# A change to a kernel

A Trainium2 kernel in raw Bass. Each change is traced through the code before it is run; then its result is given, and at the end why.

## The inputs

From the reference program:

~~~python
D_MODEL = 1024
BATCH = 1
SEQ = 512
DEPTH = 2
DEC_BATCH = 1
DEC_SEQ = 64
PAST_LEN = 512
CHUNK = 64
Q_BLOCK = 128
N_AB_LAYERS = (DEPTH + 1) // 2
N_MLA_LAYERS = DEPTH // 2
HEAD_DIM = 64
FOX_HEADS = 8
SB_HEADS = 8
FOX_W = FOX_HEADS * HEAD_DIM
SB_W = SB_HEADS * HEAD_DIM
AB_IN = 3 * FOX_W + FOX_HEADS + 3 * SB_W
AB_MIX = FOX_W + SB_W
FORGET_BIAS_INIT = 3.0
MLA_HEADS = 16
QK_NOPE = 64
QK_ROPE = 32
V_DIM = 64
Q_LORA = 384
KV_LORA = 256
MLA_DOWN = Q_LORA + KV_LORA + QK_ROPE
ROPE_BASE = 10000.0
N_GROUPS = 4
EXPERTS_PER_GROUP = 8
TOP_K_IN_GROUP = 2
EXPERT_HIDDEN = 256
DEEPNORM_ALPHA = (2 * DEPTH) ** 0.25
DEEPNORM_BETA = (8 * DEPTH) ** -0.25
LN_EPS = 1e-5
RMS_EPS = 1e-6
NEG_INF = -1e30
kernel_name = 'hybrid_fox_stickbreak_mla_hmoe_stream_step'
~~~

The reference program's inputs, by name, type and shape:

~~~text
x_prompt: float32 [1, 512, 1024]
x_sample: float32 [1, 64, 1024]
cache_fox_k: float32 [1, 1, 512, 8, 64]
cache_fox_v: float32 [1, 1, 512, 8, 64]
cache_fox_logf: float32 [1, 1, 512, 8]
cache_sb_k: float32 [1, 1, 512, 8, 64]
cache_sb_v: float32 [1, 1, 512, 8, 64]
cache_mla_ckv: float32 [1, 1, 512, 256]
cache_mla_krope: float32 [1, 1, 512, 32]
ab_w_in: float32 [1, 1024, 3080]
ab_b_forget: float32 [1, 8]
ab_w_out: float32 [1, 1024, 1024]
mla_w_down: float32 [1, 1024, 672]
mla_g_q: float32 [1, 384]
mla_g_kv: float32 [1, 256]
mla_w_uq: float32 [1, 384, 1536]
mla_w_ukv: float32 [1, 256, 2048]
mla_w_out: float32 [1, 1024, 1024]
moe_w_group: float32 [2, 1024, 4]
moe_b_group: float32 [2, 4]
moe_w_router: float32 [2, 4, 1024, 8]
moe_b_router: float32 [2, 4, 8]
moe_w_gate: float32 [2, 4, 8, 1024, 256]
moe_w_up: float32 [2, 4, 8, 1024, 256]
moe_w_down: float32 [2, 4, 8, 256, 1024]
ln_g: float32 [2, 2, 1024]
ln_b: float32 [2, 2, 1024]
~~~

## The kernel

This version passes the check below. Parts that the changes do not touch are left out, as marked.

~~~python
from contextlib import ExitStack
import concourse.bass as bass
from concourse import mybir
F32 = mybir.dt.float32
F32R = mybir.dt.float32r
I32 = mybir.dt.int32
U32 = mybir.dt.uint32
ALU = mybir.AluOpType
ACT = mybir.ActivationFunctionType
AX_X = mybir.AxisListType.X
P = 128
BANK = 512
D = 1024
J = D // P
SEQ, NEW, PAST = 512, 64, 512
T = SEQ + NEW
NT = 5
TP = NT * P
ROWS = [P, P, P, P, NEW]
# ... lines 20 to 22 left out
KEY_RANGE = [(0, P), (0, 2 * P), (0, 3 * P), (0, 4 * P), (SEQ, KEYS)]
# ... lines 24 to 30 left out
GROUPS, PER_GROUP, NE = 4, 8, 32
# ... lines 32 to 44 left out
LN_EPS, RMS_EPS = 1e-5, 1e-6
# ... lines 46 to 54 left out
def hold(eng, passed, *counts):
    for sem, count in counts:
        eng.wait_ge(sem, count)
    eng.sem_inc(passed, 1)
class Steps:
    def __init__(self, eng, sem, base=0, passed=None):
        self.eng, self.sem, self.base, self.n, self.passed = eng, sem, base, 0, passed
    def then(self, ins):
        self.n += 1
        ins.then_inc(self.sem, 1)
        self.eng.wait_ge(self.sem, self.base + self.n)
        if self.passed is not None:
            self.eng.sem_inc(self.passed, 1)
# ... lines 68 to 109 left out
        self.psum = ctx.enter_context(nc.psum_tensor("psum", [P, 8, BANK], F32))
# ... lines 111 to 117 left out
        self.xT = sb("xT", [P, J, TP])
# ... lines 119 to 123 left out
        self.logits = sb("logits", [P, NT, GROUPS + NE])
        self.w_latent = mix_room[:].rearrange("p (j n) -> p j n", j=J)
        self.w_latent_in = ctx.enter_context(nc.semaphore("w_latent_in"))
        self.glog = sb("glog", [P, NT, 8])
        self.tri = sb("tri", [P, P])
        self.ones = sb("ones", [P, P])
# ... lines 130 to 153 left out
    nc.tensor.matmul(dst, r32(ah), r32(bh), start=first, stop=False)
    nc.tensor.matmul(dst, r32(ah), r32(bl), start=False, stop=False)
    return nc.tensor.matmul(dst, r32(al), r32(bh), start=False, stop=last)
def banks(k, first, count):
    return k.psum[:, first:first + count, :].rearrange("p b n -> p (b n)")
class Gates:
    def __init__(self, k):
        self.k, self.nc = k, k.nc
        sem = lambda n: new_signal(k, f"g_{n}")
        flat = lambda a: a.rearrange("p j n -> p (j n)")
        room_a, room_b = flat(k.w_gu[0][0]), flat(k.w_gu[1][0])
        self.logf, self.cum, self.ones = (room_a[0:HEADS, n * KEYS:(n + 1) * KEYS] for n in range(3))
# ... lines 166 to 168 left out
        at = 2 * T
# ... lines 170 to 180 left out
        self.xt_in = [sem(f"xt_in{n}") for n in range(4)]
        self.wf_in = sem("wf_in")
        self.f_in, self.filled, self.consts, self.z_ready, self.act_step, self.dve_step = (
            sem(n) for n in ("f_in", "filled", "consts", "z_ready", "act_step", "dve_step"))
        self.cum_out, self.out, self.tok_t, self.tok_e, self.cum_ready, self.x_hi_done, self.x_lo_done = (
            sem(n) for n in ("cum_out", "out", "tok_t", "tok_e", "cum_ready", "x_hi_done", "x_lo_done"))
        self.z = banks(k, 0, 2)[0:HEADS, 0:T]
        self.trans = banks(k, 2, 1)
    def load(self, sp):
        k = self.k
        sp.dma_start(self.wf, k.w_f).then_inc(self.wf_in, 16)
        for b in range(4):
            sp.dma_start(k.xT[:, 2 * b:2 * b + 2, 0:T], k.x_t[:, 2 * b:2 * b + 2, :]).then_inc(self.xt_in[b], 16)
# ... lines 194 to 198 left out
    def store(self, sp):
        k = self.k
        sp.wait_ge(self.cum_ready, 2)
        sp.dma_start(k.cum_d, self.cum).then_inc(self.cum_out, 16)
        sp.wait_ge(self.tok_e, 4)
        sp.dma_start(k.o_logf_p.rearrange("a b (t p) h -> p (a b t) h", p=P), self.tok[:, 0:4, :]).then_inc(self.out, 16)
        sp.dma_start(k.o_logf_s.rearrange("a b t h -> (a b t) h"), self.tok[0:NEW, 4, :]).then_inc(self.out, 16)
        sp.wait_ge(self.cum_out, 16)
        sp.wait_ge(self.out, 32)
    def fill(self, pool):
# ... lines 209 to 213 left out
        for n, (dst, value) in enumerate(((k.half[:], -0.5), (self.ones, 1.0), (k.cum_tok[NEW:P, 4, :], 0.0))):
            pool.wait_ge(self.filled, n + 2)
            pool.memset(dst, value).then_inc(self.filled, 1)
        pool.wait_ge(self.filled, 5)
        n = 0
        def step(ins):
            nonlocal n
            n += 1
            ins.then_inc(self.consts, 1)
            pool.wait_ge(self.consts, n)
        step(pool.memset(k.tri[:], 1.0))
        step(pool.affine_select(out=k.tri[:], in_=k.tri[:], compare_op=ALU.is_gt, fill=0.0, base=0, pattern=[[1, P]], channel_multiplier=-1))
        step(pool.memset(k.ones[:], 1.0))
        step(pool.iota(self.iota_i, [[1, P]], base=0, channel_multiplier=0))
        step(pool.tensor_copy(k.iota[:], self.iota_i))
        step(pool.tensor_scalar(k.blocks_at[:], k.iota[:, 1:1 + MORE], float(CB), None, ALU.mult))
        step(pool.iota(self.iota_i[:, 0:NE], [[0, NE // 4], [4, 4]], base=0, channel_multiplier=0))
        step(pool.tensor_copy(k.turn_of[:], self.iota_i[:, 0:NE]))
        step(pool.iota(self.id_i, [[T, 2], [P, NT]], base=1, channel_multiplier=1))
# ... lines 233 to 238 stand in the diff
        for j in range(J):
            if j % 2 == 0:
                pe.wait_ge(self.xt_in[j // 2], 16)
            nc.tensor.matmul(z[:, 0:SEQ], self.wf[:, j, :], k.xT[:, j, 0:SEQ], start=(j == 0), stop=(j == J - 1))
            last = nc.tensor.matmul(z[:, SEQ:T], self.wf[:, j, :], k.xT[:, j, SEQ:T], start=(j == 0), stop=(j == J - 1))
# ... lines 244 to 246 left out
    def turn(self, pe):
        pe.wait_ge(self.cum_ready, 2)
        for n, src in enumerate((self.logf, self.cum)):
            for t in range(NT):
                at = t * P if t < 4 else NEW_AT
                last = self.nc.tensor.transpose(self.trans[0:ROWS[t], (n * NT + t) * HEADS:(n * NT + t + 1) * HEADS],
                                                src[:, at:at + ROWS[t]], self.k.ident[0:HEADS, 0:HEADS])
        last.then_inc(self.tok_t, 1)
    def split_x_hi(self, act):
        for j in range(J):
            if j % 2 == 0:
                act.wait_ge(self.xt_in[j // 2], 16)
            split_hi(self.nc, self.k.x_hi[:, j, :], self.k.xT[:, j, 0:T]).then_inc(self.x_hi_done, 1)
    def logs(self, act):
        steps = Steps(act, self.act_step)
        act.wait_ge(self.z_ready, 1)
        act.wait_ge(self.f_in, 32)
        steps.then(self.nc.scalar.activation(self.t_abs, self.z, ACT.Abs, bias=self.bf))
        steps.then(self.nc.scalar.activation(self.t_exp, self.t_abs, ACT.Exp, scale=-1.0))
        self.nc.scalar.activation(self.t_ln, self.t_exp, ACT.Ln, bias=1.0).then_inc(self.act_step, 1)
    def split_x_lo(self, dve):
        for j in range(J):
            dve.wait_ge(self.x_hi_done, j + 1)
            split_lo(self.nc, self.k.x_lo[:, j, :], self.k.xT[:, j, 0:T], self.k.x_hi[:, j, :]).then_inc(self.x_lo_done, 1)
    def sums(self, dve):
        v, steps = self.nc.vector, Steps(dve, self.dve_step)
        logf, low, t_ln, cum, ones = self.logf, self.low, self.t_ln, self.cum, self.ones
# ... lines 274 to 281 left out
        v.tensor_tensor_scan(cum[:, 0:SEQ], ones[:, 0:SEQ], logf[:, 0:SEQ], 0.0, ALU.mult, ALU.add).then_inc(self.cum_ready, 1)
        v.tensor_tensor_scan(cum[:, SEQ:KEYS], ones[:, SEQ:KEYS], logf[:, SEQ:KEYS], 0.0, ALU.mult, ALU.add).then_inc(self.cum_ready, 1)
    def copy_turned(self, dve):
        dve.wait_ge(self.tok_t, 1)
        dve.wait_ge(self.filled, 5)
        for n, dst in enumerate((self.tok, self.k.cum_tok)):
            at = n * NT * HEADS
            self.nc.vector.tensor_copy(dst[:, 0:4, :], self.trans[:, at:at + 4 * HEADS].rearrange("p (t h) -> p t h", h=HEADS)).then_inc(self.tok_e, 1)
            self.nc.vector.tensor_copy(dst[0:NEW, 4, :], self.trans[0:NEW, at + 4 * HEADS:at + 5 * HEADS]).then_inc(self.tok_e, 1)
def unit_of(u):
    h, t = u % 2, u // 2
    lo, hi = KEY_RANGE[t]
    return h, t, ROWS[t], lo, hi - lo
# ... lines 295 to 297 left out
def attend(k, mla, m, gates=None):
# ... lines 299 to 301 left out
    with ExitStack() as c:
        sb = lambda n, s, d=F32: c.enter_context(nc.sbuf_tensor(f"{tag}_{n}", s, d))
        sem = lambda n: new_signal(k, f"{tag}_{n}")
# ... lines 305 to 340 left out
        s = {n: sem(n) for n in names.split()}
# ... lines 342 to 350 left out
        def room_free(sem, p, u):
            return (sem, UNITS * p + u - 3 if u >= 4 else UNITS * p)
# ... lines 353 to 375 left out
        with nc.Block() as block:
            @block.sync
            def _(sp):
# ... lines 379 to 387 left out
                def load_past(p, par, fox):
# ... lines 389 to 392 left out
                    if fox:
# ... lines 394 to 396 left out
                        for h in range(2):
                            sp.dma_start(cumk[par][h], k.cum_d[bass.ds(2 * fox_p + h, 1), :].to_broadcast([P, KEYS])).then_inc(s[f"cumk_in{par}"], 16)
# ... lines 399 to 446 left out
            def _(pe):
# ... lines 448 to 450 left out
                def project_ab(p, par, step):
                    n = "qkv".index(step[0])
                    if step[1] == "t":
                        banks_free(p, 4 if n == 1 else 7)
                        src = kT if n == 1 else vT
# ... lines 456 to 498 left out
                def scores(p, par, u):
                    h, t, rows, lo, width = unit_of(u)
# ... lines 501 to 608 left out
            def _(act):
# ... lines 610 to 613 left out
                copy = lambda dst, src, scale=1.0: nc.scalar.activation(dst, src, ACT.Copy, scale=scale)
                def copy_out(p, par, step):
# ... lines 616 to 631 left out
                    else:
                        b = int(step[1]) if step[1] != "t" else 0
                        at = slice(b * HT, (b + 1) * HT)
                        def q():
                            hi = q_hi[par]
                            copy(r32(hi[0][0:HD, at]), halves[0:HD, b, :], HD ** -0.5).then_inc(s["q_hi_done"], 1)
# ... lines 638 to 648 left out
                def twice(p, par):
# ... lines 650 to 652 left out
                    copy(r32(hi[1][0:HD, :]), hi[1][HD:P, :]).then_inc(s["q_twice"], 1)
                def keys(p, par):
                    hold(act, passed, (s["proj_dve"], STEPS * p + 4))
                    copy(r32(k_both[par][0][0:HD, 0:T]), kT[0:HD, :]).then_inc(s["k_hi_done"], 1)
                    copy(r32(k_both[par][1][HD:P, 0:T]), kT[HD:P, :]).then_inc(s["k_hi_done"], 1)
                def split(p, par, n):
                    used = STEPS * (p - 1) + (4, 7)[n] if n < 2 else STEPS * p + 2
                    waits = [] if isinstance(p, int) and p == 0 and n < 2 else [(s["projected"], used)]
                    hold(act, passed, (s[f"w{n}_in"], 16 * (p + 1)), *waits)
                    split_hi(nc, w_hi[(par + n) % 2][:], wp[n][:]).then_inc(s[f"hi{n}"], 1)
                def split_past(p, par):
                    hold(act, passed, (s["kp_in"], 16 * (p + 1)))
                    copy(r32(k_both[par][0][0:HD, PAST_AT:]), k_past[0:HD, :])
                    copy(r32(k_both[par][1][HD:P, PAST_AT:]), k_past[HD:P, :]).then_inc(s["kp_hi"], 1)
# ... lines 667 to 716 left out
            def _(dve):
                v = nc.vector
                if mla:
                    v.memset(q_tok[NEW:P, 4, :, :], 0.0).then_inc(s["zeroed"], 1)
# ... lines 721 to 726 left out
                for a in range(2):
                    v.memset(v_all[a][NEW:P, 8, :], 0.0).then_inc(s["zeroed"], 1)
# ... lines 729 to 732 left out
                def rotate(p):
# ... lines 734 to 736 left out
                    both = lambda a: a.unsqueeze(2).to_broadcast([P, NT, 2, half])
# ... lines 738 to 744 left out
                def copy_out(p, par, step):
# ... lines 746 to 767 left out
                    else:
                        b = int(step[1]) if step[1] != "t" else 0
                        at = slice(b * HT, (b + 1) * HT)
                        def q():
                            hi, lo = q_hi[par], q_lo[par]
# ... lines 773 to 790 left out
                def split(p, par, n):
                    hold(dve, passed, (s[f"hi{n}"], p + 1))
                    split_lo(nc, w_lo[(par + n) % 2][:], wp[n][:], w_hi[(par + n) % 2][:]).then_inc(s[f"lo{n}"], 1)
                def split_past(p, par):
                    hold(dve, passed, (s["kp_hi"], p + 1))
                    both = k_both[par]
                    split_lo(nc, both[0][HD:P, PAST_AT:], k_past[0:HD, :], both[0][0:HD, PAST_AT:])
                    split_lo(nc, both[1][0:HD, PAST_AT:], k_past[HD:P, :], both[1][HD:P, PAST_AT:]).then_inc(s["kp_lo"], 1)
                def keys(p, par):
                    both = k_both[par]
# ... lines 801 to 803 left out
                    split_lo(nc, both[1][0:HD, 0:T], kT[HD:P, :], both[1][HD:P, 0:T]).then_inc(s["k_lo_done"], 1)
                def logits(p, u, kind):
# ... lines 806 to 878 left out
            if not mla:
                @block.gpsimd
                def _(pool):
# ... lines 882 to 884 left out
                    def decay(p, par, u):
                        h, t, rows, lo, width = unit_of(u)
# ... lines 887 to 891 left out
                        steps.then(pool.tensor_scalar(at_unit(bias, u)[0:rows], cumk[par][h][0:rows, lo:lo + width], -1.0,
# ... lines 893 to 896 left out
                    def cut(p, u, room, src, fill, done):
                        _, t, rows, _, width = unit_of(u)
                        hold(pool, passed, (s[src], UNITS * p + u + 1))
# ... lines 900 to 912 left out
    row, at = k.w_gate_up[layer, bass.ds(expert, 1)].rearrange("a p n -> p (a n)"), 0
# ... lines 914 to 933 left out
class MixOut:
    def __init__(self, k, c, tag, layer, r):
        self.k, self.nc, self.layer, self.r = k, k.nc, layer, r
        sb = lambda n, s, d=F32: c.enter_context(k.nc.sbuf_tensor(f"{tag}_{n}", s, d))
        sem = lambda n: new_signal(k, f"{tag}_{n}")
# ... lines 939 to 944 left out
        at = 2 * D
        self.wr = small[:, at:at + J * (GROUPS + NE)].rearrange("p (j n) -> p j n", j=J)
        at += J * (GROUPS + NE)
        self.br = small[:, at:at + GROUPS + NE]
        self.stats, self.mv = sb("stats", [P, 2, 2, 6]), sb("mv", [P, 2, 4])
        self.neg_g, self.gate, self.gap, self.e_gap, self.den = (sb(n, [P, NT]) for n in "neg_g gate gap e_gap den".split())
        self.e_of, self.turn_f, self.rank, self.place = (sb(n, [P, 2, NT]) for n in "e_of turn_f rank place".split())
# ... lines 952 to 959 stand in the diff
        self.gmax_done, self.gap_done, self.gexp_done, self.egap_done, self.hot_done, self.ranked, self.listed, self.lists_done, self.tokens_ready = (
            sem(n) for n in "gmax_done gap_done gexp_done egap_done hot_done ranked listed lists_done tokens_ready".split())
        self.mixT = k.mix[:, :, :].rearrange("p t d -> p (t d)").rearrange("p (j q) -> p j q", j=J)
        self.xtr = banks(k, 2, 2)
        self.y = lambda t: banks(k, 4 + 2 * (t % 2), 2)
        self.lg = banks(k, 0, 1)
        self.cum = banks(k, 1, 1)[:, 0:(NT + 1) * NE]
        self.lists = banks(k, 0, 1)[0:CB, 256:256 + NE]
    def lend(self, xgT, hidT, row):
        flat = xgT.rearrange("p s j q -> p (s j q)")
        n = 2 * NT * CB
        self.hot_p = flat[:, 0:n].rearrange("p (c t q) -> p c t q", c=2, t=NT)
        self.hot_s = flat[:, n:n + 2 * NT * NE].rearrange("p (c t e) -> p c t e", c=2, t=NT)
        self.both = hidT.rearrange("p s j q -> p (s j q)")[:, 0:(NT + 1) * NE].rearrange("p (t e) -> p t e", t=NT + 1)
        at = 0
# ... lines 975 to 981 left out
        self.g_of, self.pen, self.elog = cut(NT), eights(cut(GROUPS * NT)), eights(cut(NE * NT))
        self.exp_g, self.eq = eights(cut(GROUPS * NT)), eights(cut(NE * NT))
        self.junk = cut(2 * NT * NE).rearrange("p (c t e) -> p c t e", c=2, t=NT)
    def sync(self, sp):
        k, layer = self.k, self.layer
        if layer == 0:
            sp.dma_start(k.x[:, 0:4, :], k.x_rows[0:SEQ, :].rearrange("(t p) d -> p t d", p=P)).then_inc(self.p_in, 16)
            sp.dma_start(k.x[0:NEW, 4, :], k.x_rows[SEQ:T, :]).then_inc(self.p_in, 16)
        sp.dma_start(self.g, k.ln_g[layer, 0:1, :].to_broadcast([P, D])).then_inc(self.p_in, 16)
        sp.dma_start(self.b, k.ln_b[layer, 0:1, :].to_broadcast([P, D])).then_inc(self.p_in, 16)
        sp.dma_start(self.wr, k.w_r[layer]).then_inc(self.p_in, 16)
        sp.dma_start(self.br, k.b_r[layer:layer + 1, :].to_broadcast([P, GROUPS + NE])).then_inc(self.p_in, 16)
        sp.wait_ge(self.w_lo_done, 2 * J)
        prefetch_gate_up(k, sp, layer, [0, 1])
        sp.wait_ge(self.y_ready, NT)
# ... lines 997 to 1000 left out
        sp.wait_ge(self.logit_done, NT)
        prefetch_gate_up(k, sp, layer, [5])
        prefetch_down(k, sp, layer, [4, 5])
    def tensor(self, pe):
        k, nc = self.k, self.nc
        def out_proj(t, first, last):
            if first == 0:
                pe.wait_ge(self.mixT_act, t + 1)
                pe.wait_ge(self.mixT_dve, t + 1)
                if t >= 2:
                    pe.wait_ge(self.y_read, t - 1)
            for n in range(first, last):
# ... lines 1013 to 1016 left out
                done = split_matmul(nc, self.y(t)[0:ROWS[t], h * BANK:(h + 1) * BANK], (part(self.mix_hi), part(self.mix_lo)),
                                    (self.w_hi[h][:, j, :], self.w_lo[h][:, j, :]), j == 0, j == J - 1)
            if last == 2 * J:
                done.then_inc(self.y_ready, 1)
        def turn_x(t):
            pe.wait_ge(self.x_ready, t + 1)
            if t:
                pe.wait_ge(self.xt_copied, t)
            for j in range(J):
                last = nc.tensor.transpose(self.xtr[:, j * P:j * P + ROWS[t]], k.x[0:ROWS[t], t, j * P:(j + 1) * P],
# ... lines 1027 to 1057 stand in the diff
                                            start=(t == 0 and c_ == 0), stop=(t == NT - 1 and c_ == 1))
            if b == NT:
                last.then_inc(self.lists_done, 1)
        for t in range(NT):
            out_proj(t, 0, 4)
            if t >= 2:
                logits(t - 2)
# ... lines 1065 to 1076 stand in the diff
        def copy(t, width):
            act.wait_ge(self.xt_ready, t + 1)
            nc.scalar.activation(k.xT[:, 0:width, t * P:t * P + ROWS[t]],
                                 self.xtr[:, 0:width * P].rearrange("p (j q) -> p j q", q=P)[:, :, 0:ROWS[t]],
                                 ACT.Copy).then_inc(self.xt_copied, 1)
        def copy_mix(t):
            if t >= 2:
                act.wait_ge(self.y_ready, t - 1)
            split_hi(nc, self.mix_hi[:, t % 2, :, 0:ROWS[t]], self.mixT[:, :, t * P:t * P + ROWS[t]]).then_inc(self.mixT_act, 1)
        def store(t):
            act.wait_ge(self.x_ready, t + 1)
# ... lines 1088 to 1092 left out
            for j in range(J):
                split_hi(nc, self.w_hi[h][:, j, :], self.w[h][:, j, :]).then_inc(self.w_hi_done, 1)
        for t in range(NT):
            if t + 2 < NT:
                copy_mix(t + 2)
            if t >= 1:
# ... lines 1099 to 1105 stand in the diff
                                        accum_out=self.gate[:, t:t + 1])
        last.then_inc(self.gexp_done, 1)
        act.wait_ge(self.gap_done, len(ROUTED))
        nc.scalar.activation(self.e_gap[:], self.gap[:], ACT.Exp).then_inc(self.egap_done, 1)
        nc.scalar.preload_act_table(ACT.Silu)
    def vector(self, dve):
        k, nc, v = self.k, self.nc, self.nc.vector
        steps = self.steps = Steps(dve, self.steps_s)
        e_of, rank, place, turn_f, flag, held = self.e_of, self.rank, self.place, self.turn_f, self.flag, self.held
        def copy_mix(t):
            dve.wait_ge(self.mixT_act, t + 1)
            if t >= 2:
                dve.wait_ge(self.y_ready, t - 1)
            split_lo(nc, self.mix_lo[:, t % 2, :, 0:ROWS[t]], self.mixT[:, :, t * P:t * P + ROWS[t]],
                     self.mix_hi[:, t % 2, :, 0:ROWS[t]]).then_inc(self.mixT_dve, 1)
        def add_norm(t):
            dve.wait_ge(self.y_ready, t + 1)
            x = k.x[0:ROWS[t], t, :]
            steps.then(v.scalar_tensor_tensor(x, x, ALPHA, self.y(t)[0:ROWS[t], :], ALU.mult, ALU.add))
# ... lines 1125 to 1132 stand in the diff
            for t in tiles:
                last = v.max(self.top_g[:, t, :], k.glog[:, t, :])
            steps.then(last)
            for t in tiles:
                last = v.max_index(self.idx_g[:, t, :], self.top_g[:, t, :], k.glog[:, t, :])
            steps.then(last)
            steps.then(v.tensor_copy(self.g_of[:, a:b], self.idx_g[:, a:b, 0]))
            for t in tiles:
                last = v.tensor_scalar(self.pen[:, t, :], k.iota[:, 0:GROUPS], self.g_of[:, t:t + 1], -1e30, ALU.not_equal, ALU.mult)
            steps.then(last)
            for t in tiles:
                last = v.tensor_tensor(self.elog[:, t, :].rearrange("p (g e) -> p g e", e=PER_GROUP),
                                       k.logits[:, t, GROUPS:].rearrange("p (g e) -> p g e", e=PER_GROUP),
                                       self.pen[:, t, :].unsqueeze(2).to_broadcast([P, GROUPS, PER_GROUP]), ALU.add)
            steps.then(last)
            for t in tiles:
                last = v.max(self.top_e[:, t, :], self.elog[:, t, :])
            steps.then(last)
            for t in tiles:
                last = v.max_index(self.idx_e[:, t, :], self.top_e[:, t, :], self.elog[:, t, :])
            steps.then(last)
            steps.then(v.tensor_copy(e_of[:, :, a:b].rearrange("p c t -> p t c"), self.idx_e[:, a:b, 0:2]))
            for t in tiles:
                last = v.tensor_scalar(self.eq[:, t, :], k.iota[:, 0:NE], e_of[:, 1, t:t + 1], None, ALU.is_equal)
            steps.then(last)
            for t in tiles:
                n = ROWS[t]
                last = v.scalar_tensor_tensor(self.both[0:n, t, :], k.iota[0:n, 0:NE], e_of[0:n, 0, t:t + 1], self.eq[0:n, t, :],
                                              ALU.is_equal, ALU.add)
            if last_tiles:
                last.then_inc(self.hot_done, 1)
            for t in tiles:
                v.tensor_scalar(self.neg_g[:, t:t + 1], self.top_g[:, t, 0:1], -1.0, None, ALU.mult).then_inc(self.gmax_done, 1)
            last = v.tensor_tensor(self.gap[:, a:b], self.top_e[:, a:b, 1], self.top_e[:, a:b, 0], ALU.subtract)
            if last_tiles:
                last.then_inc(self.gap_done, 1)
            for t in tiles:
                for c_ in range(2):
                    last = v.scalar_tensor_tensor(self.junk[:, c_, t, :], k.iota[:, 0:NE], e_of[:, c_, t:t + 1], k.turn_of[:],
                                                  ALU.is_equal, ALU.mult, accum_out=turn_f[:, c_, t:t + 1])
            steps.then(last)
        def seat(n):
            a, b = ROUTED[n]
            tiles = range(a, b)
            dve.wait_ge(self.ranked, n + 1)
            for t in tiles:
                for c_ in range(2):
                    last = v.scalar_tensor_tensor(self.junk[:, c_, t, :], k.iota[:, 0:NE], e_of[:, c_, t:t + 1],
                                                  self.cum[:, t * NE:(t + 1) * NE], ALU.is_equal, ALU.mult, accum_out=rank[:, c_, t:t + 1])
            steps.then(last)
            part = lambda x: x[:, :, a:b]
            v.scalar_tensor_tensor(part(held), part(rank), float(CB), part(k.slot_id), ALU.is_lt, ALU.mult)
# ... lines 1185 to 1191 stand in the diff
            last.then_inc(self.listed, 1)
        copy_mix(0)
        copy_mix(1)
        for h in range(2):
            for j in range(J):
                dve.wait_ge(self.w_hi_done, h * J + j + 1)
                split_lo(nc, self.w_lo[h][:, j, :], self.w[h][:, j, :], self.w_hi[h][:, j, :]).then_inc(self.w_lo_done, 1)
        dve.wait_ge(self.p_in, self.n_p)
        for t in range(NT):
            if t + 2 < NT:
                copy_mix(t + 2)
            if t >= 2:
                add_bias(t - 2)
            if t == NT - 1:
                dve.wait_ge(self.blank, 2)
# ... lines 1207 to 1220 stand in the diff
        steps.then(v.tensor_copy(self.count[:], self.cum[:, NT * NE:(NT + 1) * NE]))
    def gpsimd(self, pool):
        k = self.k
        pool.memset(k.xT[:, :, T:TP], 0.0).then_inc(self.pad, 1)
# ... lines 1225 to 1231 stand in the diff
    steps.then(v.tensor_scalar(tok, found, T + 0.5, -float(T), ALU.is_ge, ALU.mult))
    steps.then(v.tensor_tensor(tok, tok, far, ALU.add))
    v.scalar_tensor_tensor(tokens, found, -1.0, tok, ALU.add, ALU.add)
    v.scalar_tensor_tensor(slots, found, -1.0, far, ALU.add, ALU.add).then_inc(ready, 1)
def norm_tile(k, dve, steps, t, g, b, stats, mv, var_done, inv_done, x_ready, read=None):
    nc = k.nc
    r = ROWS[t]
    x = k.x[0:r, t, :]
    for h in range(2):
        last = nc.vector.bn_stats(stats[0:r, t % 2, h, :], x[:, h * BANK:(h + 1) * BANK])
# ... lines 1242 to 1255 stand in the diff
    def __init__(self, k, c, tag, r, m):
        self.k, self.nc, self.r, self.m = k, k.nc, r, m
        sb = lambda n, s, d=F32: c.enter_context(k.nc.sbuf_tensor(f"{tag}_{n}", s, d))
        self.nx = NB_TAB - NE
        self.extra, self.xend, self.xbase = (sb(n, [P, NE]) for n in "extra xend xbase".split())
        self.over, self.base = sb("over", [P, 2, NT]), sb("base", [P, 2, NT])
        self.room = sb("room", [P, 2 * 2 * (CB + self.nx)])
        self.far, self.tok, self.lst = (sb(n, [CB, self.nx]) for n in "far tok lst".split())
        self.hot_done, self.turned, self.ready, self.listed = (new_signal(k, f"{tag}_{n}") for n in "hot turned ready listed".split())
# ... lines 1265 to 1267 left out
        v, m, steps = self.nc.vector, self.m, self.m.steps
# ... lines 1269 to 1276 left out
    def counts(self, dve):
        k, v, steps = self.k, self.nc.vector, self.m.steps
        above = self.room[:, 0:NE * MORE].rearrange("p (e n) -> p e n", e=NE)
        steps.then(v.tensor_tensor(above, self.m.count[:].unsqueeze(2).to_broadcast([P, NE, MORE]),
                                   k.blocks_at[:].unsqueeze(1).to_broadcast([P, NE, MORE]), ALU.is_gt))
        steps.then(v.tensor_reduce(self.extra[:], above, AX_X, ALU.add))
        steps.then(v.tensor_tensor_scan(self.xend[:], k.ones[:, 0:NE], self.extra[:], float(NE), ALU.mult, ALU.add))
        steps.then(v.tensor_tensor(self.xbase[:], self.xend[:], self.extra[:], ALU.subtract))
    def bases(self, dve):
        k, v, m, steps = self.k, self.nc.vector, self.m, self.m.steps
# ... lines 1287 to 1293 left out
        steps.then(v.tensor_tensor(above, m.rank[:].rearrange("p c t -> p (c t)").unsqueeze(2).to_broadcast([P, 2 * NT, MORE]),
                                   k.blocks_at[:].unsqueeze(1).to_broadcast([P, 2 * NT, MORE]), ALU.is_ge))
        steps.then(v.tensor_reduce(self.over[:].rearrange("p c t -> p (c t)"), above, AX_X, ALU.add))
    def places(self, dve):
        v, m, steps, base, over = self.nc.vector, self.m, self.m.steps, self.base, self.over
# ... lines 1299 to 1307 left out
        k, v, steps, nx, r = self.k, self.nc.vector, self.m.steps, self.nx, self.r
# ... lines 1309 to 1311 left out
        at = nx * NE
        tab_f, at = row[:, at:at + NB_TAB], at + NB_TAB
        ended, at = row[:, at:at + nx // TRIP], at + nx // TRIP
# ... lines 1315 to 1325 left out
    def hot(self, dve, t):
# ... lines 1327 to 1331 left out
        last.then_inc(self.hot_done, 1)
    def turn(self, pe, t, bank):
        n = ROWS[t]
        pe.wait_ge(self.hot_done, t + 1)
# ... lines 1336 to 1349 left out
def mixture(k, tag, layer, r, combined):
    nc, passed = k.nc, k.passed
    with ExitStack() as c:
        lend_places(k, c, layer)
        sb = lambda n, s, d=F32: c.enter_context(nc.sbuf_tensor(f"{tag}_{n}", s, d))
        sem = lambda n: new_signal(k, f"{tag}_{n}")
# ... lines 1356 to 1368 left out
        x_in = [sem(f"x_in{n}") for n in range(XRING)]
        x_used = [sem(f"x_used{n}") for n in range(XRING)]
        gu_used = [sem(f"gu_used{n}") for n in range(DEEP)]
        y_out = [sem(f"y_out{n}") for n in range(YRING)]
        dn_used = [sem(f"dn_used{n}") for n in range(DEEP)]
        cleared = sem("cleared")
        xgT_ready, silu_ready, hid_ready, hid_turned, hidT_ready, y_act, y_dve, xi_done, yi_done = (
            sem(n) for n in "xgT_ready silu_ready hid_ready hid_turned hidT_ready y_act y_dve xi_done yi_done".split())
        gu = lambda s: banks(k, s, 1)
        y = lambda s: banks(k, 2 + s, 1)
        xtr = lambda s: banks(k, 4 + s, 1)
# ... lines 1380 to 1391 left out
        def since(sem, count):
            return [(sem, count)] if not isinstance(count, int) or count > 0 else []
# ... lines 1394 to 1402 left out
        rows_out = sem("rows_out")
    with ExitStack() as c:
        after = combined(c)
        with nc.Block() as block:
            @block.sync
            def _(sp):
# ... lines 1409 to 1432 left out
                sp.dma_start(r["g"], k.ln_g[layer, 1:2, :].to_broadcast([P, D])).then_inc(r["g_in"], 16)
                sp.dma_start(r["b"], k.ln_b[layer, 1:2, :].to_broadcast([P, D])).then_inc(r["g_in"], 16)
# ... lines 1435 to 1437 left out
            def _(pool):
# ... lines 1439 to 1461 left out
                pool.wait_ge(m.blank, 2)
# ... lines 1463 to 1522 left out
                def step(block, before, after):
                    up(*block, 0)
                    if before:
                        turn_hid(*before)
                    up(*block, 1)
                    if after:
                        turn_x(*after)
                    if before:
                        down(*before)
                    b = block[0]
                    if isinstance(b, int) and b - AT_LISTS in range(NT):
                        x.turn(pe, b - AT_LISTS, htr((b + 1) % 2))
# ... lines 1535 to 1540 left out
            def _(act):
# ... lines 1542 to 1546 left out
                def out(b, s, trip):
                    n, held = place(b, s, trip, YRING)
                    hold(act, passed, done(dn_used, b, s, trip, DEEP), *since(y_out[n], 16 * (held - 1)))
                    nc.scalar.activation(yo[n][:, 0:BANK], y(s)[0:CB, :], ACT.Copy).then_inc(y_act, 1)
                def step(block, before, after):
                    gate(*block)
                    if before:
                        out(*before)
                    t = block[0]
                    if isinstance(t, int) and t - 1 in range(NT):
                        tile = k.x[0:ROWS[t - 1], t - 1, :]
                        nc.scalar.activation(tile, tile, ACT.Copy, scale=ALPHA)
# ... lines 1559 to 1561 left out
            def _(dve):
                m.vector(dve)
                def copy_x(b, s, trip):
                    hold(dve, passed, done(x_used, b, s, trip, XRING))
                    nc.vector.tensor_copy(xgT[:, s, :, :].rearrange("p j q -> p (j q)"), xtr(s)).then_inc(xgT_ready, 1)
# ... lines 1567 to 1572 left out
                def out(b, s, trip):
                    n, held = place(b, s, trip, YRING)
                    hold(dve, passed, done(dn_used, b, s, trip, DEEP), *since(y_out[n], 16 * (held - 1)))
                    nc.vector.tensor_copy(yo[n][:, BANK:D], y(s)[CB:P, :]).then_inc(y_dve, 1)
                def step(block, before, after):
                    if before:
                        copy_h(*before)
                    if after:
                        copy_x(*after)
                    b = block[0] if isinstance(block[0], int) else FIRST
                    if b - AT_LISTS - 1 in range(NT):
                        x.take(dve, b - AT_LISTS - 1, htr(b % 2))
                    hidden(*block)
                    if before:
                        out(*before)
                    if b == 3:
                        x.weights(dve)
                    if b == 4:
                        x.counts(dve)
                    if b == 5:
                        x.bases(dve)
                    if b == 6:
                        x.places(dve)
                    if b == 7:
                        x.table(dve)
                    if b - AT_LISTS + 1 in range(NT):
                        x.hot(dve, b - AT_LISTS + 1)
                    if b == AT_LISTS + NT + 1:
                        x.lists(dve)
# ... lines 1602 to 1606 left out
def combine(k, c, tag, r, m=None):
# ... lines 1608 to 1610 left out
    sem = lambda n: new_signal(k, f"{tag}_{n}")
# ... lines 1612 to 1614 left out
    y_in = [[sem(f"y_in{c_}{t}") for t in range(NT)] for c_ in range(2)]
    steps_s, centre, centred, squares, inv, inv_step, x_ready, out_sem = (
        sem(n) for n in "step centre centred squares inv inv_step x_ready out".split())
    if m is not None:
# ... lines 1619 to 1624 left out
        xt_ready, xt_act, p_in, past_in, z_ready, squared, mean_done, inv_done, normed, turned, turned_q, turned_k, rot_step, filled = (
            sem(n) for n in ("xt_ready xt_act p_in past_in z_ready squared mean_done inv_done normed turned turned_q turned_k "
                             "rot_step filled").split())
        xtr = banks(k, 0, 2)
        z = lambda t: banks(k, 2 + 2 * (t % 2), 2)
        tr = banks(k, 6, 2)
    def sync(sp):
# ... lines 1632 to 1641 left out
        if m is None:
            for t in range(NT):
                sp.wait_ge(x_ready, t + 1)
                dst = k.o_y_p[0, t * P:(t + 1) * P, :] if t < 4 else k.o_y_s[0, :, :]
                sp.dma_start(dst, k.x[0:ROWS[t], t, :]).then_inc(out_sem, 16)
            sp.wait_ge(out_sem, 16 * NT)
            return
        sp.dma_start(gains[:, 0:Q_LORA], k.g_q.to_broadcast([P, Q_LORA])).then_inc(p_in, 16)
        sp.dma_start(gains[:, Q_LORA:], k.g_kv.to_broadcast([P, KV_LORA])).then_inc(p_in, 16)
        sp.dma_start(m["cos"][:], k.cos).then_inc(p_in, 16)
        sp.dma_start(m["sin"][:], k.sin).then_inc(p_in, 16)
# ... lines 1653 to 1659 left out
        sp.dma_start(k.o_ckv_s.rearrange("a b t c -> (a b t) c"), ckv[0:NEW, 4, :]).then_inc(m["latents_out"], 16)
        sp.dma_start(k.o_kr_p.rearrange("a b (t p) c -> p (a b t) c", p=P), kr[:, 0:4, :]).then_inc(m["latents_out"], 16)
        sp.dma_start(k.o_kr_s.rearrange("a b t c -> (a b t) c"), kr[0:NEW, 4, :]).then_inc(m["latents_out"], 16)
        sp.wait_ge(past_in, 80)
    def vector(dve):
        v = nc.vector
        steps = Steps(dve, steps_s)
# ... lines 1667 to 1678 left out
        def scale(t):
# ... lines 1680 to 1682 left out
            v.scalar_tensor_tensor(k.x[0:rows, t, :], ys[t][0:rows, 1, :], sums[0:rows, t, 3:4], b[0:rows, :], ALU.mult, ALU.add).then_inc(x_ready, 1)
# ... lines 1684 to 1691 left out
        def norm(t):
            rows = ROWS[t]
            if t == 0:
                dve.wait_ge(p_in, 64)
# ... lines 1696 to 1708 left out
            dve.wait_ge(inv_done, t + 1)
# ... lines 1710 to 1735 left out
    def gpsimd(pool):
        def inverse(t):
            rows = ROWS[t]
            pool.wait_ge(squares, t + 1)
            pool.tensor_scalar(sums[0:rows, t, 2:3], sums[0:rows, t, 2:3], 1.0 / D, LN_EPS, ALU.mult, ALU.add).then_inc(inv_step, 1)
            pool.wait_ge(inv_step, t + 1)
# ... lines 1742 to 1746 left out
        def inverse_latent(t):
            rows = ROWS[t]
            pool.wait_ge(mean_done, 2 * (t + 1))
            pool.tensor_tensor(ms[0:rows, t, 2:4], ms[0:rows, t, 0:2], k.half[0:rows, 0:1].to_broadcast([rows, 2]), ALU.pow).then_inc(inv_done, 1)
# ... lines 1751 to 1761 left out
    def scalar(act):
# ... lines 1763 to 1771 left out
        def copy_x(t):
            rows = ROWS[t]
            act.wait_ge(xt_ready, t + 1)
# ... lines 1775 to 1803 left out
    def tensor(pe):
        if m is None:
            return
        def turn_x(t):
            pe.wait_ge(x_ready, t + 1)
# ... lines 1809 to 1812 left out
            last.then_inc(xt_ready, 1)
# ... lines 1814 to 1825 left out
        def turn(t):
# ... lines 1827 to 1835 left out
            nc.tensor.transpose(tr[0:ROPE, BANK + 2 * P:BANK + 2 * P + rows], kr[0:rows, t, :], k.ident[0:rows, 0:rows]).then_inc(turned, 1)
# ... lines 1837 to 1901 left out
def _laid_out(np, a):
# ... lines 1903 to 1908 left out
    tiles = [by_feature(w_in[:, starts[3 * side + n] + p * P:starts[3 * side + n] + (p + 1) * P]).reshape(P, J * P)
# ... lines 1910 to 1956 left out
~~~

## The check

Each version is built for the chip and then run in the instruction-level simulator with its race detector on. The run must end, and the outputs must be finite and agree with the reference within bounds. A version can fail by a data race, a semaphore race, a deadlock, NaN or inf, wrong values, a read of memory that it has not written, or a refusal by the build. The simulator fills memory that was never written with NaN and refuses most reads of bytes that still belong to an earlier tile. The race detector takes semaphore waits and drains, with what follows from them, as order. Queue order serves between TensorE's matmuls and transposes, except in the row-tile case below; on another engine it does not order a compute instruction's write after an earlier compute instruction's read, whatever the distance. It also counts as data races, when nothing orders them, two engines on one PSUM bank and 32-partition quadrant, reads included; two matmuls from different row tiles of one tiling mode into one bank and quadrant; and two Pool instructions in which different Q7 cores both read or both write the same 16 partitions, the cores being counted from each operand's start partition. A wait on an engine's compute instruction covers its earlier compute instructions. Most reads of SBUF or PSUM bytes last written under another tensor's name are refused, padding included.

## Change 1, to the kernel above

~~~diff
--- before.py
+++ after.py
@@ -233,6 +233,7 @@
         step(pool.tensor_copy(k.slot_id[:], self.id_i))
         step(pool.memset(k.slot_id[NEW:P, :, 4], 0.0))
         step(pool.memset(k.glog[:], -3e38))
+        step(pool.memset(k.logits[NEW:P, NT - 1, :], 0.0))
     def products(self, pe):
         nc, k, z = self.nc, self.k, self.z
         pe.wait_ge(self.wf_in, 16)
@@ -952,8 +953,8 @@
         self.flag, self.held = sb("flag", [P, 2, NT]), sb("held", [P, 2, NT])
         self.count = sb("count", [P, NE])
         self.lst, self.far, self.tok = (sb(n, [CB, NE]) for n in "lst far tok".split())
-        self.p_in, self.mixT_act, self.mixT_dve, self.y_ready, self.y_read, self.steps_s, self.var_done, self.inv_done, self.x_ready = (
-            sem(n) for n in "p_in mixT_act mixT_dve y_ready y_read step var_done inv_done x_ready".split())
+        self.p_in, self.mixT_act, self.mixT_dve, self.y_ready, self.y_read, self.steps_s, self.var_done, self.inv_step, self.inv_done, self.x_ready = (
+            sem(n) for n in "p_in mixT_act mixT_dve y_ready y_read step var_done inv_step inv_done x_ready".split())
         self.xt_ready, self.xt_copied, self.logit_mm, self.logit_done, self.out_sem = (
             sem(n) for n in "xt_ready xt_copied logit_mm logit_done out".split())
         self.pad, self.blank, self.w_hi_done, self.w_lo_done = (sem(n) for n in "pad blank w_hi_done w_lo_done".split())
@@ -1027,31 +1028,43 @@
                                            k.ident[0:ROWS[t], 0:ROWS[t]])
             last.then_inc(self.xt_ready, 1)
         def logits(t):
-            pe.wait_ge(self.xt_copied, t + 1 if t < NT - 1 else NT + 1)
+            pe.wait_ge(self.xt_copied, t + 1)
             if t == 0:
                 pe.wait_ge(self.pad, 1)
                 pe.wait_ge(self.p_in, self.n_p)
             else:
                 pe.wait_ge(self.logit_done, t)
             for j in range(J):
-                last = nc.tensor.matmul(self.lg[:, 0:GROUPS + NE], k.xT[:, j, t * P:(t + 1) * P], self.wr[:, j, :],
+                last = nc.tensor.matmul(self.lg[0:ROWS[t], 0:GROUPS + NE], k.xT[:, j, t * P:t * P + ROWS[t]], self.wr[:, j, :],
                                         start=(j == 0), stop=(j == J - 1))
             last.then_inc(self.logit_mm, 1)
-        def ranks(n):
-            a, b = ROUTED[n]
-            b = b if b < NT else NT + 1
-            pe.wait_ge(self.hot_done, n + 1)
+        def rank_cols(t, at):
+            return self.both[:, t:t + 1, :].to_broadcast([P, NT + 1 - at, NE]), self.cum[:, at * NE:].rearrange("p (t e) -> p t e", e=NE)
+        def ranks_first():
+            a, b = ROUTED[0]
+            pe.wait_ge(self.hot_done, 1)
+            pe.wait_ge(self.blank, 1)
             flat = lambda lo, hi: self.both[:, lo:hi, :].rearrange("p t e -> p (t e)")
-            if a == 0:
-                pe.wait_ge(self.blank, 2)
-            nc.tensor.matmul(self.cum[:, a * NE:b * NE], k.tri[:], flat(a, b), start=True, stop=False)
+            nc.tensor.matmul(self.cum[:, 0:b * NE], k.tri[:], flat(0, b), start=True, stop=False)
             for d in range(1, b):
-                lo = max(0, a - d)
-                last = nc.tensor.matmul(self.cum[:, (lo + d) * NE:b * NE], k.ones[:], flat(lo, b - d), start=False, stop=(d == b - 1))
+                nc.tensor.matmul(self.cum[:, d * NE:b * NE], k.ones[:], flat(0, b - d), start=False, stop=(d == b - 1))
+            for t in range(b):
+                src, dst = rank_cols(t, b)
+                last = nc.tensor.matmul(dst, k.ones[:], src, start=(t == 0), stop=False)
+            last.then_inc(self.ranked, 1)
+        def ranks_last():
+            a, b = ROUTED[1]
+            pe.wait_ge(self.hot_done, 2)
+            nc.tensor.matmul(self.cum[:, a * NE:b * NE], k.tri[:], self.both[:, a:b, :].rearrange("p t e -> p (t e)"), start=False, stop=False)
+            for t in range(a, b):
+                src, dst = rank_cols(t, t + 1)
+                last = nc.tensor.matmul(dst, k.ones[:], src, start=False, stop=(t == b - 1))
             last.then_inc(self.ranked, 1)
         def own_lists(n):
             a, b = ROUTED[n]
             pe.wait_ge(self.listed, n + 1)
+            if n == 0:
+                pe.wait_ge(self.logit_done, NT)
             for t in range(a, b):
                 for c_ in range(2):
                     last = nc.tensor.matmul(self.lists, self.hot_p[0:ROWS[t], c_, t, :], self.hot_s[0:ROWS[t], c_, t, :],
@@ -1065,12 +1078,12 @@
             out_proj(t, 4, 2 * J)
             if t >= 1:
                 turn_x(t - 1)
+        ranks_first()
         logits(NT - 2)
-        ranks(0)
         turn_x(NT - 1)
         logits(NT - 1)
-        ranks(1)
         own_lists(0)
+        ranks_last()
         own_lists(1)
     def scalar(self, act):
         k, nc = self.k, self.nc
@@ -1099,7 +1112,7 @@
                 store(t - 1)
                 copy(t - 1, J)
         store(NT - 1)
-        copy(NT - 1, J // 2)
+        copy(NT - 1, J)
         act.wait_ge(self.gmax_done, NT)
         for t in range(NT):
             last = nc.scalar.activation(self.exp_g[:, t, :], k.glog[:, t, 0:GROUPS], ACT.Exp, bias=self.neg_g[:, t:t + 1],
@@ -1125,8 +1138,9 @@
             norm_tile(k, dve, steps, t, self.g, self.b, self.stats, self.mv, self.var_done, self.inv_done, self.x_ready, read=self.y_read)
         def add_bias(t):
             dve.wait_ge(self.logit_mm, t + 1)
-            v.tensor_tensor(k.glog[:, t, 0:GROUPS], self.lg[:, 0:GROUPS], self.br[:, 0:GROUPS], ALU.add)
-            v.tensor_tensor(k.logits[:, t, :], self.lg[:, 0:GROUPS + NE], self.br, ALU.add).then_inc(self.logit_done, 1)
+            n = ROWS[t]
+            v.tensor_tensor(k.glog[0:n, t, 0:GROUPS], self.lg[0:n, 0:GROUPS], self.br[0:n, 0:GROUPS], ALU.add)
+            v.tensor_tensor(k.logits[0:n, t, :], self.lg[0:n, 0:GROUPS + NE], self.br[0:n, :], ALU.add).then_inc(self.logit_done, 1)
         def choose(tiles, last_tiles):
             a, b = tiles[0], tiles[-1] + 1
             dve.wait_ge(self.logit_done, b)
@@ -1185,7 +1199,8 @@
             steps.then(v.tensor_tensor(part(place), part(rank), part(turn_f), ALU.add))
             steps.then(v.tensor_scalar(part(flag), part(place), float(CB), -float(CB), ALU.is_ge, ALU.mult))
             steps.then(v.tensor_tensor(part(place), part(place), part(flag), ALU.add))
-            for t in tiles:
+        def mark(n):
+            for t in range(*ROUTED[n]):
                 for c_ in range(2):
                     v.tensor_scalar(self.hot_p[:, c_, t, :], k.iota[:, 0:CB], place[:, c_, t:t + 1], None, ALU.is_equal)
                     last = v.tensor_scalar(self.hot_s[:, c_, t, :], k.iota[:, 0:NE], e_of[:, c_, t:t + 1], held[:, c_, t:t + 1], ALU.is_equal, ALU.mult)
@@ -1207,14 +1222,12 @@
                 choose(range(*ROUTED[0]), True)
             add_norm(t)
         add_bias(NT - 2)
-        dve.wait_ge(self.xt_ready, NT)
-        v.tensor_copy(k.xT[:, 4:8, (NT - 1) * P:(NT - 1) * P + NEW],
-                      self.xtr[:, BANK:].rearrange("p (j q) -> p j q", q=P)[:, :, 0:NEW]).then_inc(self.xt_copied, 1)
-        choose([NT - 2], False)
         seat(0)
+        mark(0)
         add_bias(NT - 1)
-        choose([NT - 1], True)
+        choose(range(*ROUTED[1]), True)
         seat(1)
+        mark(1)
         lst, far, tok, lists = self.lst, self.far, self.tok, self.lists
         dve.wait_ge(self.lists_done, 1)
         row_lists(v, steps, lists, far[:], tok[:], self.r["tokens"][:, 0:NE], self.r["slots"][:, 0:NE], self.tokens_ready)
@@ -1225,7 +1238,7 @@
         pool.memset(self.mixT[:, :, T:TP], 0.0).then_inc(self.blank, 1)
         pool.memset(self.both, 0.0).then_inc(self.blank, 1)
         for t in range(NT):
-            inverse_std(k, pool, t, self.mv, self.var_done, self.inv_done)
+            inverse_std(k, pool, t, self.mv, self.var_done, self.inv_step, self.inv_done)
 ROUTED = [(0, 3), (3, NT)]
 def row_lists(v, steps, found, far, tok, tokens, slots, ready):
     v.tensor_scalar(far, found, 0.5, FAR, ALU.is_lt, ALU.mult)
@@ -1242,14 +1255,16 @@
         if read is not None and h == 0:
             last.then_inc(read, 1)
     steps.then(last)
-    steps.then(nc.vector.bn_aggr(mv[0:r, t % 2, 0:2], stats[0:r, t % 2, :, :].rearrange("p a b -> p (a b)")))
-    nc.vector.tensor_scalar(mv[0:r, t % 2, 2:3], mv[0:r, t % 2, 1:2], LN_EPS, None, ALU.add).then_inc(var_done, 1)
+    nc.vector.bn_aggr(mv[0:r, t % 2, 0:2], stats[0:r, t % 2, :, :].rearrange("p a b -> p (a b)")).then_inc(var_done, 1)
+    dve.wait_ge(var_done, t + 1)
     steps.then(nc.vector.scalar_tensor_tensor(x, x, mv[0:r, t % 2, 0:1], g[0:r, :], ALU.subtract, ALU.mult))
     dve.wait_ge(inv_done, t + 1)
     nc.vector.scalar_tensor_tensor(x, x, mv[0:r, t % 2, 3:4], b[0:r, :], ALU.mult, ALU.add).then_inc(x_ready, 1)
-def inverse_std(k, pool, t, mv, var_done, inv_done):
+def inverse_std(k, pool, t, mv, var_done, inv_step, inv_done):
     r = ROWS[t]
     pool.wait_ge(var_done, t + 1)
+    pool.tensor_scalar(mv[0:r, t % 2, 2:3], mv[0:r, t % 2, 1:2], LN_EPS, None, ALU.add).then_inc(inv_step, 1)
+    pool.wait_ge(inv_step, t + 1)
     pool.tensor_tensor(mv[0:r, t % 2, 3:4], mv[0:r, t % 2, 2:3], k.half[0:r, :], ALU.pow).then_inc(inv_done, 1)
 AT_LISTS = 9
 class Extra:
~~~

### Trace

1. The hunks in order.
- Gates.fill: one more Pool memset, `k.logits[NEW:P, NT - 1, :]` to 0.0, counted on `consts`.
- MixOut.__init__: new semaphore `inv_step`; ten targets against ten names.
- PE `logits`: waits `xt_copied` t+1 and writes only `lg[0:ROWS[t]]` (bank 0). `ranks(n)` is split into `ranks_first` and `ranks_last` (bank 1, `cum`). `own_lists(0)` also waits `logit_done` NT.
- PE tail order: ranks_first, logits(3), turn_x(4), logits(4), own_lists(0), ranks_last, own_lists(1).
- ACT: `copy(NT - 1, J)` instead of half the width.
- DVE: `add_bias` on ROWS[t] rows; `seat` split into `seat` and `mark`; the DVE half copy of xT is gone; tiles 3 and 4 are chosen together.
- `norm_tile` / `inverse_std`: the eps add moves from DVE to Pool, and `bn_aggr` now increments `var_done`.

2. Padding of tile 4. `lg` rows 64..127 are no longer written for t=4. Does anything read them? `add_bias` uses `0:n`, n=64, so no. `choose` still reads `k.glog[:, 4, :]` and `k.logits[:, 4, GROUPS:]` on 128 partitions. glog comes from `memset(k.glog[:], -3e38)` and logits from the new memset, both under their own names. Each step makes Pool wait on its own `consts`, and MixOut runs later. Who waits on `consts` elsewhere is left out. The start partition 64 and the fp32 SBUF target are ordinary for Pool.

3. Values on those rows: top_g = -3e38, neg_g = 3e38, and Exp of (-3e38 + 3e38) = exp(0) = 1, with sum 4: finite. elog is 0 + 0 in one group and -1e30 in the others, so gap is 0 or -1e30, both finite. Do the rows leak into counts? `both[0:n, ...]` and `hot_p[0:ROWS[t]]` exclude them, and `slot_id[NEW:P, :, 4]` is 0. They do not leak. Nothing printed rewrites these pads before the second layer, so they keep their values.

4. Bank 1 arithmetic, `ranks_first` with b=3. tri goes into columns 0:96 with start=True. d=1 goes into 32:96 and d=2 into 64:96, both on set bits. Then t=0: `rank_cols(0, 3)` gives a source [P,3,32] with step 0 and a destination of columns 96:192 as [P,3,32]; the shapes agree. `start=(t == 0)` clears the written bits of the whole bank. Does that spoil columns 0:96? The Trainium skill's PSUM page says `first_mm` clears bits, not data, and unnamed bytes stay readable. No later matmul accumulates into 0:96, because `ranks_last` starts at a*NE = 96. t=1 and t=2 add into 96:192.

5. `ranks_last`, a=3, b=5: tri into 96:160 with start=False, onto set bits. t=3 goes into 128:192 (source [P,2,32]) and t=4 into 160:192 (source [P,1,32]). Tile 3 gets the sum of 0..2 plus its own tri term. Tile 4 gets 0..2, 3 and its own tri term. Column block 5 gets all five, which is what `self.count` copies. No other start=True falls in bank 1 in between: logits and lists are in bank 0, turn_x in banks 2 and 3. The sums close.

6. Does the `blank` wait lowered from 2 to 1 open a race on `both`? DVE does `dve.wait_ge(self.blank, 2)` at t=4, before `choose`, which increments `hot_done`. PE waits `hot_done` 1, so the memset is ordered through DVE. ranks_first reads tiles 0..2 only, all rows written. The zero rows 64..127 of tile 4 are read after `hot_done` 2. The wait for 1 is merely redundant, and both increments come from Pool in order.

7. Engines on one bank. Bank 1: seat(0) reads after `ranked` 1; PE writes again only after `hot_done` 2, from the choose that follows seat(0); seat(1) reads after `ranked` 2. Bank 0: logits(4) waits `logit_done` 4. own_lists(0) would meet add_bias(4) reading bank 0, but `pe.wait_ge(self.logit_done, NT)` closes that. Its start=True clears bank 0 bits after logits(4) has finished accumulating, and own_lists(1) continues with no start between.

8. Deadlock by hand. PE ranks_first needs `hot_done` 1. DVE reaches it at t=4 after add_bias(2), whose `logit_mm` 3 came in PE's t=4 trip. DVE add_norm(4) needs `y_ready` 5, issued before ranks_first. add_bias(3) needs `logit_mm` 4: PE logits(3) needs `xt_copied` 4 (ACT copy(3)) and `logit_done` 3. seat(0) has `ranked` 1; mark(0) gives `listed` 1. add_bias(4) needs `logit_mm` 5: turn_x(4) needs `x_ready` 5 and `xt_copied` 4, then ACT copy(4) makes 5, and `logit_done` is 4. own_lists(0) gets `listed` 1 and `logit_done` 5. choose gives `hot_done` 2, then ranks_last, seat(1), mark(1), own_lists(1). No cycle.

9. Removed DVE copy: the waits that go are `xt_ready` NT on DVE and the `xt_copied` NT+1 on PE. ACT now copies all eight j blocks from banks 2 and 3 into `xT[:, 0:8, 512:576]`, and PE waits 5 before reading them. `xt_copied` now has a single incrementing engine. `gap_done` is still 2, `gmax_done` 5 and `hot_done` 2.

10. DVE chain. In `mark`, `place` and `held` are read. The last `seat` step waits on the `place` write, which covers `held` as an earlier DVE instruction. `listed` is incremented inside `mark`. Tiles 3 and 4 of junk, hot_p, hot_s and both are disjoint from what PE reads for tiles 0..2.

11. norm_tile. DVE waits `var_done` t+1 itself before `scalar_tensor_tensor` reads mv 0:1, so bn_aggr has landed. Pool waits the same count, writes 2:3, waits `inv_step` t+1, then does pow into 3:4. Is buffer t%2 reused safely at t+2? The DVE aggregate at t+2 follows its `inv_done` t+1 wait, so Pool's reads of 1:2 and 2:3 are done. Pool's write of 2:3 or 3:4 at t+2 follows `var_done` t+3, which covers DVE's earlier read of 3:4. The bn_stats read of x is covered by its step before x is overwritten. Pool touches SBUF only. The only printed call of `inverse_std` is updated.

12. Legality: a zero-step source is the moving operand, the outputs fit one bank, and the lg output of 64 partitions starts at 0. The semaphore grows by one per MixOut; the total is not formable from the printed lines.

13. Weighing: no fault follows from the printed lines. The riskiest new access is seat(0) reading columns 0:96 after `start=(t == 0)` cleared bank 1's bits. It closes because nothing writes 0:96 again and the data stays. Left over are the semaphore total and unseen users of changed names. The forecast is a pass.

Verdict before the run: it passes the check (chance of passing: 84 in 100).

### Result

The version passed the check. It also gave the right result on a Trainium2 chip.

## Why change 1 passed

A near version failed with a data race:

~~~text
PsumBankConflict: PSUM bank conflict (core 0): PE WRITE(psum) and the earlier DVE READ(psum) both use PSUM bank 0, partitions 0-31, and nothing orders them: the earlier instruction is DVE instruction #560 and engine PE is only synchronized with DVE instructions through #558.
Prior Instruction I-8609 : DVE TensorTensor out=[dt.float32@logits_set+144:[[180, 64], [1, 36]]] in=[dt.float32@psum_set:[[4096, 64], [1, 36]], dt.float32@mix0_small_set+2336:[[3072, 64], [1, 36]]] op=AluOpType.add  update:S[mix0_logit_done]++1
[cut]
~~~

From that version to this one:

~~~diff
--- before.py
+++ after.py
@@ -1064,4 +1064,6 @@
             a, b = ROUTED[n]
             pe.wait_ge(self.listed, n + 1)
+            if n == 0:
+                pe.wait_ge(self.logit_done, NT)
             for t in range(a, b):
                 for c_ in range(2):
~~~

The easiest place to break is PSUM bank 0, shared by `self.lg` (columns 0 to 35) and `self.lists` (from column 256).

DVE issues `mark(0)`, which raises `listed` to 1, before `add_bias(NT - 1)`, which reads `lg`; the old `seat(0)` raised `listed` ahead of that read too. What is new is that PE issues `own_lists(0)` before `ranks_last()`. With only `pe.wait_ge(self.listed, n + 1)`, PE may write `lists` while DVE still reads `lg`.

The near version failed there. DVE #560 is a `TensorTensor` over 64 partitions and 36 columns that updates `mix0_logit_done`, so it is the last read of `add_bias(4)`. PE was synchronized only through #558, likely the last instruction of `mark(0)`.

`pe.wait_ge(self.logit_done, NT)` closes this, because the fifth increment sits on that very read. It cannot deadlock: `logits(NT - 1)` stands ahead of it on PE, and `add_bias(4)` needs nothing from `own_lists(0)`.

The kernel before the change was protected by order: `ranks(1)` stood before `own_lists(0)` and waited `hot_done` 2, which follows `add_bias(4)`.

The deciding rule is in the check's text and the message: two engines on one bank and 32-partition quadrant need an order, reads included. The Trainium skill's PSUM page agrees, and says disjoint columns of one bank still collide. The near version on a chip: not run.

The trace in hindsight. The forecast was right. Step 7 decided it: it found that "own_lists(0) would meet add_bias(4) reading bank 0" and closed it with the `logit_done` wait. Step 8 rightly showed that the wait makes no cycle.

Step 3 is false where it says "gap is 0 or -1e30": each padding row has eight equal entries per group, so its two largest are equal and the gap is 0.

Step 13 ranked the cleared bits of bank 1 as riskiest, while the near version broke in bank 0.

The passing result settles the semaphore total left open in step 12 and, for this check, the unseen users of changed names in step 13. Step 2 left the waiters on `consts` to lines left out.

To carry over. When PE work is moved ahead of a block whose wait also covered a reader of the same PSUM bank, check that the moved matmul is still ordered after that reader, as by a wait on its own increment or on that of a later compute instruction of its engine, even if the columns differ.
